# A change to a kernel

A Trainium2 kernel in raw Bass. Each change is traced through the code before it is run; then its result is given, and at the end why.

## The inputs

From the reference program:

~~~python
D_MODEL = 2048
BATCH = 1
SEQ = 256
DEPTH = 2
CTX_LEN = 256
GRID_W = 64
Q_BLOCK = 128
ROPE_THETA = 10000.0
EPS = 1e-6
GQA_HEADS = 8
GQA_KV_HEADS = 2
GQA_GROUP = GQA_HEADS // GQA_KV_HEADS
GQA_HEAD_DIM = 128
GQA_WIDTH = GQA_HEADS * GQA_HEAD_DIM
MLA_HEADS = 8
MLA_NOPE_DIM = 128
MLA_ROPE_DIM = 64
MLA_QK_DIM = MLA_NOPE_DIM + MLA_ROPE_DIM
MLA_V_DIM = 128
MLA_Q_RANK = 512
MLA_KV_RANK = 512
MLA_WIDTH = MLA_HEADS * MLA_V_DIM
D_MIX = GQA_WIDTH + MLA_WIDTH
IN_SIZES = (GQA_WIDTH, GQA_KV_HEADS * GQA_HEAD_DIM, GQA_KV_HEADS * GQA_HEAD_DIM, GQA_WIDTH,
            MLA_Q_RANK, MLA_KV_RANK, MLA_ROPE_DIM, MLA_WIDTH)
D_IN = GQA_WIDTH + 2 * GQA_KV_HEADS * GQA_HEAD_DIM + GQA_WIDTH + MLA_Q_RANK + MLA_KV_RANK + MLA_ROPE_DIM + MLA_WIDTH
DEPTH_2 = 1
CHUNK = 64
Q_BLOCK_2 = 2 * CHUNK
MIX_WIDTH = D_MODEL
ATTN_WIDTH = MIX_WIDTH // 2
ATTN_HEADS = 8
ATTN_HEAD_DIM = ATTN_WIDTH // ATTN_HEADS
LRU_WIDTH = MIX_WIDTH - ATTN_WIDTH
LRU_BLOCKS = 8
CONV_WIDTH = 4
def setup_inputs(seed=0):
    out = dict(first_inputs(seed))
    for name, value in second_inputs(seed + 1).items():
        if name != "x":
            out[name + "_2"] = value
    return out
def setup_inputs(seed=0):
    import zlib
    import numpy as np
    out = dict(_drawn_inputs(seed))
    spreads = {}
    factors = {'b_ada': 5.084,
     'norm_g': 8.0,
     'q_gain': 8.0,
     'k_gain': 8.0,
     'cq_gain': 8.0,
     'ckv_gain': 8.0,
     'conv_b_2': 3.819,
     'lru_b_a_2': 38.438,
     'lru_b_x_2': 8.0,
     'g_attn_out_2': 2.913,
     'g_lru_out_2': 3.094}
    for name, (base, spread) in spreads.items():
        noise = np.random.default_rng([zlib.crc32(name.encode()), seed]).standard_normal(out[name].shape)
        drawn = base * np.exp(spread * noise) if base else spread * noise
        out[name] = __import__('jax').numpy.asarray(drawn.astype(out[name].dtype))
    for name, factor in factors.items():
        out[name] = (out[name] * factor).astype(out[name].dtype)
    return out
~~~

## The kernel

This version passes the check below. Parts that the changes do not touch are left out, as marked.

~~~python
from contextlib import ExitStack
import numpy as np
import concourse.bass as bass
from concourse import mybir
F32 = mybir.dt.float32
F32R = mybir.dt.float32r
U32 = mybir.dt.uint32
ALU = mybir.AluOpType
ACT = mybir.ActivationFunctionType
AX_X = mybir.AxisListType.X
P = 128
D = 2048
DC = D // P
S = 256
# ... lines 15 to 17 left out
HEADS = 8
KV_HEADS = 2
HD = 128
ROPE_D = 64
RANK = 512
RC = RANK // P
SLOTS = 2
HALVES = 4
TILES = 16
PANEL = TILES * P
GRID_W = 64
# ... lines 29 to 31 left out
EARLY = 4
EARLY_STEPS = 2 * TOPK
EARLY_SLOTS = 3
DENSE_SLOTS = 4
# ... lines 36 to 42 left out
CTX, LAT = 0, 1
GQA_SCALE = float(HD) ** -0.5
MLA_SCALE = float(HD + ROPE_D) ** -0.5
COLS = {}
# ... lines 47 to 51 left out
    COLS[_name] = _n
    _n += _w
NCOLS = _n
# ... lines 55 to 59 left out
    _n += _w
NCONSTS = _n
# ... lines 62 to 70 stand in the diff
    panels = [(0, "ada", i) for i in range(DC)]
    for layer in range(DEPTH):
        first = (("k", 2), ("v", 2), ("kr", 1), ("q", 8)) if layer else (("q", 8), ("k", 2), ("v", 2), ("kr", 1))
        for kind, n in first + (("cq", 4), ("ckv", 4), ("g", 16), ("uqr", 1), ("uqn", 2), ("ukn", 2), ("uv", 2), ("out", DC)):
# ... lines 75 to 79 left out
    for kind, n in (("out", DC), ("pq", DC), ("pk", 1), ("u", N_EXP // P)):
        panels += [(2, kind, i) for i in range(n)]
    return panels
def build(nc, panels, ada, xin, cvec, cols_d, consts_d, bada_d, bf_d, peer_u, peer_v, out):
    plan = make_plan()
    ctx = ExitStack()
    with ctx:
        def sb(name, shape, dt=F32):
            return ctx.enter_context(nc.sbuf_tensor(name, shape, dt))
        def sem(name):
            return ctx.enter_context(nc.semaphore(name))
        psum = ctx.enter_context(nc.psum_tensor("psum", [P, 8, 512], F32))
        HL = 0
        HALF = DC * T2
        AR = HL + 2 * HALF
        RING = AR + 10752
        WHL = RING + SLOTS * PANEL
        ADAR = WHL + HALVES * PANEL
# ... lines 98 to 102 left out
        xstore = nc.dram_tensor("xstore", [P, DC * S], F32).ap()
        dots = nc.dram_tensor("dots", [N_EXP * S, 1], F32).ap()
        gstore = nc.dram_tensor("gstore", [P, DC * T2], F32).ap()
        def region(off, *shape):
            n = int(np.prod(shape))
            v = memh[:, off:off + n] if off < AR else memr[:, off - AR:off - AR + n]
            if len(shape) == 2:
                v = v.rearrange("p (a b) -> p a b", a=shape[0])
            if len(shape) == 3:
                v = v.rearrange("p (a b c) -> p a b c", a=shape[0], b=shape[1])
            return v
        def split_view(name, off, *shape):
            return nc.alloc_sbuf_tensor_at(name, [P] + list(shape), F32R, offset=(base_h if off < AR else base_r) + 4 * off)
        first_u = len(plan) - N_EXP // P
# ... lines 117 to 124 stand in the diff
        for j in range(37):
            slot_of[first_1 + j] = ((first_1 % SLOTS, (first_1 + 1) % SLOTS, SPARE)[j % 3])
# ... lines 127 to 129 left out
        for i, s_ in enumerate(slot_of):
# ... lines 131 to 140 left out
        h_hi, h_lo = split_view("h_hi", HL, DC, T2), split_view("h_lo", HL + HALF, DC, T2)
        l_hi, l_lo = split_view("l_hi", HL, DC, S), split_view("l_lo", HL + DC * S, DC, S)
        w_hi = split_view("w_hi", WHL, HALVES, TILES // 2, P)
        w_lo = split_view("w_lo", WHL + HALVES * PANEL // 2, HALVES, TILES // 2, P)
        cols = sb("cols", [P, NCOLS])
        consts = sb("consts", [P, NCONSTS])
        bada = sb("bada", [P, N_ADA])
        bf = sb("bf", [P, 1])
        ones = sb("ones", [P, P])
        eps_t = sb("eps_t", [P, 1])
        mod = sb("mod", [P, N_ADA, 2])
        scl = sb("scl", [P, DC, 2])
        junk = sb("junk", [P, D], mybir.dt.bfloat16)
        sq = sb("sq", [P, 3, T2])
        root1 = junk[:, 0:2 * S].bitcast(F32)
        rt = region(WHL + (HALVES - 1) * PANEL // 2, 2, T2)
# ... lines 157 to 161 left out
        sc = sb("sc", [P, DC, 2])
        stat = sb("stat", [P, 3, 4])
        def col(name, i=0):
            return cols[:, COLS[name] + i:COLS[name] + i + 1]
# ... lines 166 to 171 stand in the diff
        x_in = [sem(f"x_in{i}") for i in range(2)]
        x_out = sem("x_out")
# ... lines 174 to 181 stand in the diff
        hi_ready = sem("hi_ready")
        lo_ready = sem("lo_ready")
        half_used = sem("half_used")
        xh_ready = sem("xh_ready")
        xl_ready = sem("xl_ready")
        modulated = sem("modulated")
# ... lines 188 to 195 stand in the diff
        sq_ready = sem("sq_ready")
        sq_used = sem("sq_used")
        rinv_ready = sem("rinv_ready")
        normed = sem("normed")
        mean_ready = sem("mean_ready")
        y_ready = sem("y_ready")
# ... lines 202 to 240 left out
        setup_done = sem("setup_done")
        stages = []
        totals = dict(out=0, V=0, A=0, N=0, sq=0, ms=0, swap=0, unit=0, head=0, xn=0, ada=0, xh=0, xl=0, md=0, half=0, gate=0)
        split_out = []
        split_of = {}
        outs = []
        ada_after = {}
        gate_slot, gate_use = [], []
        def stage(kind, **kw):
            st = dict(kind=kind, n0=dict(totals), k=len(stages), **kw)
            stages.append(st)
            return st
# ... lines 253 to 281 left out
        def norm(groups):
            st = stage("norm", groups=groups, engines=("pe", "act", "dve"), seam=bool(groups[0].get("summed")))
            for gr in groups:
                gr.update(sq0=totals["sq"], ms=totals["ms"], xn=totals["xn"])
                gr.update(md=totals["md"], xh=totals["xh"])
                if gr.get("summed"):
                    gr["summed"]["sums"] = gr
                totals["sq"] += len(gr["x"]) * (2 if "fused" in gr else 1)
                totals["ms"] += 2 if "fused" in gr else 1
                gr["xl"] = totals["xl"]
                if "hi" in gr:
                    totals["xl"] += len(gr["x"])
                    totals["xn"] += DC // 2 if gr.get("early") else len(gr["x"])
                    totals["xh"] += len(gr["x"])
                    totals["md"] += sum(not dve_modulates(gr, c) for c in range(DC)) if "streams" in gr else 0
            return st
# ... lines 298 to 344 left out
        X = region(AR, DC, T2)
        for layer in range(DEPTH):
# ... lines 347 to 355 left out
            H = region(HL + HALF, DC, T2)
# ... lines 357 to 360 left out
            kn = region(HL + HALF // 2, 8, T2)
# ... lines 362 to 375 stand in the diff
                           "g": (None, lo)}[kind]
                o = dict(x=(h_hi[:, :, t0:T2], h_lo[:, :, t0:T2]), w=T2 - t0, eng="V" if t0 == 0 else "A", act=ACT.Copy)
# ... lines 378 to 381 left out
                turns = [dict(turn=[vT[:, b, P * t:P * t + P] for t in range(4)], after=[outs[-2], outs[-1]],
                              eng="VA"[b], dst=v[:, b, :, :], view="p (t d) -> p t d", act=ACT.Copy)
# ... lines 384 to 462 left out
        X = X[:, :, S:T2]
        H = region(HL + DC * S, DC, S)
        B = HL + HALF
        LXW = S + 3
        lx = region(AR, 8, LXW)
        hs = region(AR, 8, S)
        at = AR + 8 * LXW
# ... lines 470 to 485 left out
        norm([dict(x=[X[:, c, :] for c in range(DC)], w=D, y=[H[:, c, :] for c in range(DC)], summed=summed, fused=True,
                   gain=[("final_g", c) for c in range(DC)], streams=[(slice(0, S), LAT)], a=ADA0[2], **halves)])
# ... lines 488 to 498 left out
        mix = gemm(g, 42, in2)
        mix["mix"] = True
        for p_, o in enumerate(mix["outs"]):
# ... lines 502 to 509 left out
        mixed = stage("mixed", engines=("pe", "act", "dve"))
        mix["groups"] = mixed["groups"] = []
        for first, gain in ((0, "g_attn"), (8, "g_lru")):
# ... lines 513 to 517 left out
        X2, H2 = region(AR, DC, S), region(AR + 4096, DC, S)
# ... lines 519 to 524 left out
        summed = gemm(g, DC, out2)
# ... lines 526 to 528 left out
        norm([dict(x=[X2[:, c, :] for c in range(DC)], w=D, y=[H2[:, c, :] for c in range(DC)],
                   streams=[(slice(0, S), LAT)], a=ADA0[2] + 3 * DC, summed=summed, **halves)])
# ... lines 531 to 536 left out
        add(queries, [dict(turn=[H2[:, 4 * b + j, 0:P] for j in range(4)], eng="VA"[b % 2], act=ACT.Copy,
                           dst=hx[:, 512 * b:512 * b + 512]) for b in range(4)])
# ... lines 539 to 557 left out
        st = gemm(g, N_EXP // P, dense)
# ... lines 559 to 564 left out
        final = stage("final", engines=("pe", "act", "dve"), sq0=totals["sq"])
        stage("store_out", x=X2, engines=("sp",))
        assert totals["ada"] == N_ADA - DC, totals
        for st in stages:
# ... lines 569 to 571 left out
            if st["kind"] == "norm" and "hi" in st["groups"][0]:
                nxt = next(s_ for s_ in stages[st["k"]:] if s_["kind"] == "gemm")
                st["next"], nxt["norm"] = nxt, st
                if st["groups"][0].get("summed"):
# ... lines 576 to 588 stand in the diff
            if me in ("act", "dve") and st.get("seam"):
                upto = 0
            if me != "sp" and "follows" in st or me == "pe" and "after_split" in st:
                upto = 0
            for e in ("pe", "act", "dve"):
                if e != me and ended(e, upto):
                    eng.wait_ge(done[e], ended(e, upto))
            n_in = [sum(s["kind"] == "load_x" and s["part"] == i for s in stages[:st["k"]]) for i in range(2)]
# ... lines 597 to 603 stand in the diff
            if n_out and me in ("act", "dve") and st["kind"] == "gemm":
                eng.wait_ge(x_out, 16 * n_out)
        def bank(n):
            return psum[:, n, :]
# ... lines 608 to 625 left out
        ROPE_SWAPS = (5, 7, 9, 11)
        ROPE_TURNS = (7, 9, 11, 13)
# ... lines 628 to 637 stand in the diff
                s_ = (i - first_u) % DENSE_SLOTS
                sp.dma_start(region(dense_at[s_], PANEL), panels[i]).then_inc(u_in[s_], 16)
            def load_panel(i):
                if slot_of[i] == SPARE:
                    sp.dma_start(spare, panels[i].rearrange("p (a b) -> p a b", b=S)).then_inc(w_in_s[SPARE], 16)
                    return
                sp.dma_start(raw_at(i, PANEL), panels[i]).then_inc(w_in_s[slot_of[i]], 16)
# ... lines 645 to 658 left out
            for st in stages:
# ... lines 660 to 678 left out
                elif st["kind"] == "load_c2":
                    begin(sp, "sp", st)
                    sp.dma_start(cact[:, 0, :], cvec[2:3, :].broadcast_to([P, D])).then_inc(c2_in, 16)
# ... lines 682 to 685 left out
                elif st["kind"] == "store_out":
                    for c in range(0, DC, 4):
# ... lines 688 to 705 stand in the diff
                    upto = min(max(gs) + 1 + ahead, first_u + SLOTS) if gs else nxt
                    if st.get("early"):
                        while nxt < len(plan):
                            if nxt == first_u + SLOTS:
                                sp.wait_ge(out_full, queries["outs"][-1]["n"] + 1)
                            if nxt == first_u + SLOTS + 1:
                                if last_in_slot[5] in split_of:
                                    sp.wait_ge(lo_ready, split_of[last_in_slot[5]]["half"] + 2)
# ... lines 714 to 727 left out
        NSLOT = len(row_at)
# ... lines 729 to 766 left out
        early_in = [sem(f"early_in{i}") for i in range(EARLY_SLOTS)]
        early_used = sem("early_used")
# ... lines 769 to 778 stand in the diff
                    pool.dma_start(adar[:, s_, :], ada[i * 2 + s_]).then_inc(ada_in[s_], 16)
            begin(pool, "pool", early_st)
            for n in range(EARLY):
                pool.wait_ge(idx_ready, n + 1)
                pool.sem_inc(held, 1)
# ... lines 784 to 851 left out
        def pe_inside(pe, st, step):
            for gr in st["inside"]:
                for j, at in enumerate(gr.get("sum_at", ())):
                    if at != step:
                        continue
                    n, w = gr["sq0"] + j, gr["x"][j].shape[-1]
                    if j == 0 and gr["ms"]:
                        pe.wait_ge(rinv_ready, gr["ms"])
                    pe.wait_ge(sq_ready, n + 1)
                    pe.matmul(bank(SUM_BANK)[:, 0:w], ones[:, :], sq[:, n % 2, 0:w], start=j == 0,
                              stop=j == len(gr["x"]) - 1).then_inc(sq_used, 1)
                if gr.get("swap_at") == step:
                    if gr["sw"]:
                        pe.wait_ge(roped, gr["sw"])
                    if gr.get("stat", True):
                        pe.wait_ge(normed, gr["ms"] + 1)
                    else:
                        pe.wait_ge(evac[gr["made"][0]["eng"]], gr["made"][0]["ev"] + 1)
                    pe.matmul(bank(SWAP_BANK)[:, 0:S], con("swap2" if gr["pair"] else "swap", P), gr["rope"],
                              start=True, stop=True).then_inc(swapped, 1)
        def pe_gemm(pe, st):
            def sum_squares(first, end):
# ... lines 874 to 884 left out
                per = len(gr["x"]) // len(st["outs"])
                for j in range(first * per, end * per):
                    n = gr["sq0"] + j
                    if j == 0 and gr["ms"] >= 2:
                        pe.wait_ge(rinv_ready, gr["ms"] - 1)
                    pe.wait_ge(sq_ready, n + 1)
                    pe.matmul(bank(4 + gr["ms"] % 2)[:, 0:w], ones[:, :], sq[:, n % 2, 0:w], start=j == 0,
                              stop=j == len(gr["x"]) - 1).then_inc(sq_used, 1)
# ... lines 893 to 898 stand in the diff
                    pe_dense(pe, st, o)
# ... lines 900 to 915 left out
        def pe_dense(pe, st, o):
# ... lines 917 to 921 left out
            for half in range(2):
# ... lines 923 to 925 left out
                for t in range(2):
                    for c in range(2):
                        kc = 4 * part + 2 * half + c
# ... lines 929 to 931 left out
                ins.then_inc(out_full if half else half_used, 1)
        PAIR_LAG = 4
        def pe_pair(pe, first, second, chunks):
            for o in (first, second):
# ... lines 936 to 957 stand in the diff
                prev = outs[o["n"] - banks]
            if o["n"] >= banks and "dense" not in prev:
                pe.wait_ge(evac[prev["eng"]], prev["ev"] + 1)
            if "turn" in o:
                for p_ in o.get("after", []):
                    pe.wait_ge(evac[p_["eng"]], p_["ev"] + 1)
# ... lines 964 to 991 left out
        def pe_stats(pe, gr, first=0, end=None):
            w = gr["x"][0].shape[-1]
            if gr["ms"] >= 2 and first == 0:
                pe.wait_ge(rinv_ready, gr["ms"] - 1)
            for j in range(first, len(gr["x"]) if end is None else end):
                n = gr["sq0"] + j
                pe.wait_ge(sq_ready, n + 1)
                pe.matmul(bank(4 + gr["ms"] % 2)[:, 0:w], ones[:, :], sq[:, n % 2, 0:w], start=j == 0,
                          stop=j == len(gr["x"]) - 1).then_inc(sq_used, 1)
# ... lines 1001 to 1066 left out
                    for c in range(3):
                        pe_squares2(pe, 1, 3 * (p_ - LY0 - 6) + c)
# ... lines 1069 to 1090 stand in the diff
                if not gr.get("early") and not gr.get("summed"):
# ... lines 1092 to 1094 left out
        def pe_attend(pe, st):
# ... lines 1096 to 1153 left out
        def pe_final(pe, st):
# ... lines 1155 to 1172 left out
                    squares(2 * c2 - 3)
            for c in range(DC - 4, DC):
# ... lines 1175 to 1187 stand in the diff
            if g < first_u:
                return spare if slot_of[g] == SPARE else raw_at(g, TILES, P), w_in_s[slot_of[g]], 16 * (use_of[g] + 1)
            n, s_ = divmod(g - first_u, DENSE_SLOTS)
# ... lines 1191 to 1212 left out
        def act_half(act, o, i):
            m = o["half"] + i
            slot, loaded, count = raw_panel(o["g"])
            act.wait_ge(loaded, count)
            if m >= HALVES:
                last = m - HALVES
                if last % 2:
                    act.wait_ge(out_full, split_out[last // 2]["n"] + 1)
                else:
                    act.wait_ge(half_used, last // 2 + 1)
            a, hi, _ = half_views(slot, m, i)
            act.activation(hi, a, ACT.Copy).then_inc(hi_ready, 1)
        def dve_half(dve, o, i):
            m = o["half"] + i
            dve.wait_ge(hi_ready, m + 1)
            a, hi, lo_ = half_views(raw_panel(o["g"])[0], m, i)
            dve.tensor_tensor(lo_, a, hi.bitcast(F32), ALU.subtract).then_inc(lo_ready, 1)
# ... lines 1230 to 1319 left out
        def act_squares(act, gr):
            for j, x in enumerate(gr["x"]):
                n = gr["sq0"] + j
                if n >= 2:
                    act.wait_ge(sq_used, n - 1)
                act.activation(sq[:, n % 2, 0:x.shape[-1]], x, ACT.Square).then_inc(sq_ready, 1)
# ... lines 1326 to 1336 left out
        def act_root(act, gr, chain):
            if "fused" in gr:
                act_roots(act, gr, chain)
                return
            act.wait_ge(sq_used, gr["sq0"] + len(gr["x"]))
            if gr["ms"] >= 2:
                act.wait_ge(normed, gr["ms"] - 1)
            w = gr["x"][0].shape[-1]
# ... lines 1345 to 1360 stand in the diff
                if not gr.get("early") and not gr.get("summed"):
# ... lines 1362 to 1618 left out
        def act_final(act, st, chain):
# ... lines 1620 to 1630 left out
            act.activation(fin_rinv, fin_rinv, ACT.Exp, scale=-0.5).then_inc(fin_root, 1)
        @block.scalar
        def _(act):
            link = [0]
            def chain(ins):
                link[0] += 1
                ins.then_inc(act_link, 1)
# ... lines 1638 to 1660 stand in the diff
            both = a < ADA0[1] + 2 * DC
            for v_, m in ((0, CTX), (1, LAT)) if both else ((1 if a < ADA0[2] else 0, LAT),):
                chain(dve.tensor_tensor_reduce(junk[:, :], w, cact[:, v_, :], 1.0, 0.0, ALU.mult, ALU.add,
# ... lines 1664 to 1683 stand in the diff
                dve.scalar_tensor_tensor(scl[:, :, v_], mod[:, a:a + DC, v_], 1.0, cols[:, gc:gc + DC], ALU.add, ALU.mult)
        def dve_gemm(dve, st, chain):
# ... lines 1686 to 1764 left out
            def remainder(gr, j):
                dve.wait_ge(xh_ready, gr["xh"] + j + 1)
                dve.tensor_tensor(gr["lo"][j], gr.get("y", gr["x"])[j], gr["hi"][j].bitcast(F32),
                                  ALU.subtract).then_inc(xl_ready, 1)
# ... lines 1769 to 1774 left out
                    dve.tensor_tensor(r2, bank(4 + (gr["ms"] + 1) % 2)[:, 0:w], r, ALU.mult).then_inc(mean_ready, 1)
# ... lines 1776 to 1818 left out
                dve.tensor_scalar(sv[:, 1:2], sv[:, 0:1], -u["scale"], None, ALU.mult).then_inc(max_ready, 1)
# ... lines 1820 to 1828 left out
            def remainder(h):
                x, hi, lo_, n = st["split"][h]
                dve.wait_ge(xh_ready, n + 1)
                dve.tensor_tensor(lo_, x, hi.bitcast(F32), ALU.subtract).then_inc(y_split, 1)
# ... lines 1833 to 1883 left out
            def scaled(c):
                y = Y[:, gr["first"] + c, :]
                dve.scalar_tensor_tensor(y, y, col(gr["gain"], c), rinv2, ALU.mult, ALU.mult).then_inc(xn_ready, 1)
            def remainder(c):
                dve.wait_ge(xh_ready, gr["xh"] + c + 1)
                dve.tensor_tensor(m_lo[:, gr["first"] + c, :], Y[:, gr["first"] + c, :],
                                  m_hi[:, gr["first"] + c, :].bitcast(F32), ALU.subtract).then_inc(xl_ready, 1)
# ... lines 1891 to 2098 left out
        def _(dve):
            link = [0]
            def chain(ins):
                link[0] += 1
                ins.then_inc(dve_link, 1)
                dve.wait_ge(dve_link, link[0])
# ... lines 2105 to 2116 stand in the diff
    k = w.shape[0]
    return w[:, oc * P:oc * P + P].reshape(k // P, P, P).transpose(1, 0, 2)
def _rope_tables(dim):
    rows = S // GRID_W
    row = np.repeat(np.arange(rows, dtype=np.float32), GRID_W)
    col = np.tile(np.arange(GRID_W, dtype=np.float32), rows)
# ... lines 2123 to 2125 left out
    c, s_ = np.cos(ang).T, np.sin(ang).T
# ... lines 2127 to 2132 left out
    c, s_ = _rope_tables(HD)
    put("cos", c), put("sin", s_)
    c, s_ = _rope_tables(ROPE_D)
# ... lines 2136 to 2145 left out
def _arrays(i):
# ... lines 2147 to 2151 left out
    panels = []
    for layer in range(DEPTH):
        w = f["w_in"][layer]
        part = {n: w[:, a:b] for n, (a, b) in c1.items()}
# ... lines 2156 to 2161 left out
        part["ukn"] = ukv[:, :, :HD].reshape(RANK, HEADS * HD)
        part["uv"] = ukv[:, :, HD:].reshape(RANK, HEADS * HD)
# ... lines 2164 to 2170 stand in the diff
                panels.append(_panel(part[kind], out_chunk(n)))
# ... lines 2172 to 2176 left out
    part = {"q": w[:, 0:1024], "k": w[:, 1024:2048], "v": w[:, 2048:3072], "f": np.tile(w[:, 3072:3080], (1, 16)),
            "lx": w[:, 3080:4104], "ly": w[:, 4104:5128], "out": f["w_out_2"][0], "pq": f["peer_w_q_2"][0]}
    for _, kind, n in [p for p in make_plan() if p[0] == 2]:
# ... lines 2180 to 2188 left out
        else:
            panels.append(_panel(part[kind], out_chunk(n) if kind == "out" else n))
# ... lines 2191 to 2196 stand in the diff
    cvec = np.stack([f["c_ctx"], f["c"][0], f["c_2"][0]])
    cols = np.zeros((P, NCOLS), np.float32)
# ... lines 2199 to 2206 left out
    return dict(panels=panels, ada=ada, xin=xin, cvec=cvec, cols=cols, consts=_consts(), bada=bada,
                bf=np.tile(f["b_f_2"].reshape(HEADS, 1), (P // HEADS, 1)), peer_u=f["peer_u_2"][0], peer_v=f["peer_v_2"][0])
def kernel(**inputs):
# ... lines 2210 to 2213 left out
    for name, a in _arrays(inputs).items():
        a = np.ascontiguousarray(a)
        arrays[f"in_{name}_dram"] = a
        args.append(nc.dram_tensor(f"in_{name}_dram", a.shape, mybir.dt.from_np(a.dtype), kind="ExternalInput").ap())
# ... lines 2218 to 2222 left out
~~~

## The check

Each version is built for the chip and then run in the instruction-level simulator with its race detector on. The run must end, and the outputs must be finite and agree with the reference within bounds. A version can fail by a data race, a semaphore race, a deadlock, NaN or inf, wrong values, a read of memory that it has not written, or a refusal by the build. The simulator fills memory that was never written with NaN and refuses most reads of bytes that still belong to an earlier tile.

## Change 1, to the kernel above

~~~diff
--- before.py
+++ after.py
@@ -62,9 +62,10 @@
 ADA = [3 * DC] * DEPTH + [6 * DC]
 ADA0 = [0, 3 * DC, 6 * DC]
 N_ADA = sum(ADA)
-X_AFTER = 4
-SCALE_SLOTS = 5
-SHIFT_SLOTS = 4
+X_PARTS = 4
+PAIR_AFTER = 3
+def shift_by_columns(c):
+    return c % 4 == 3
 def out_chunk(i):
     return (i + DC // 2) % DC
 def make_plan():
@@ -117,8 +118,15 @@
         first_2 = next(i for i, p in enumerate(plan) if p[0] == 2)
         ring_at = [RING, RING + PANEL, ADAR, ADAR + PANEL, CACT, CACT + PANEL]
         dense_at = [RING, RING + PANEL, AR + 6144, CACT + D]
-        scale_at = [HL + D * (1 + i) for i in range(SCALE_SLOTS)]
-        shift_at = [ADAR, ADAR + D, HL + 6 * D, HL + 7 * D]
+        S0, T0, T1, X0, X1 = ADAR, ADAR + D, AR + 8192, AR, AR + D
+        H2, H3, L2, L3 = HL + 2 * D, HL + 3 * D, HL + HALF + 2 * D, HL + HALF + 3 * D
+        scale_at = [S0, H2, H3, S0, H2, H3, S0, H2, X0, H3, S0, H3, X0, S0, X0, S0]
+        shift_at = [T0, T1, L2, L3, T0, T1, L2, L3, T0, T1, L3, T0, T1, X1, T0, T1]
+        turned_over = {X0: 4, X1: 8}
+        def before_in(at, c):
+            return max((i for i in range(c) if at[i] == at[c]), default=None)
+        def uses_in(at, c):
+            return at[:c + 1].count(at[c])
         slot_of = [None] * DC + [i % SLOTS if i < first_2 else (i - first_2 + SLOTS) % len(ring_at) for i in range(DC, first_u)]
         first_1 = next(i for i, p in enumerate(plan) if p[0] == 1)
         SPARE = len(ring_at)
@@ -166,6 +174,10 @@
         def con(name, w):
             return consts[:, CONSTS[name]:CONSTS[name] + w]
         ident = con("ident", P)
+        cols_in = sem("cols_in")
+        x0_in = [sem(f"x0_in{i}") for i in range(X_PARTS)]
+        scl_ready = sem("scl_ready")
+        shift_ready = sem("shift_ready")
         const_in = sem("const_in")
         cvec_in = sem("cvec_in")
         cvec_ready = sem("cvec_ready")
@@ -174,8 +186,6 @@
         adak_used = sem("adak_used")
         sc_ready = sem("sc_ready")
         adak_ready = sem("adak_ready")
-        adak_row = sem("adak_row")
-        adak_col = sem("adak_col")
         c2_in = sem("c2_in")
         g_out = [sem(f"g_out{i}") for i in range(5)]
         g_in = sem("g_in")
@@ -188,8 +198,8 @@
         w_in_s = [sem(f"w_in{i}") for i in range(len(ring_at) + 1)]
         u_in = [sem(f"u_in{i}") for i in range(DENSE_SLOTS)]
         ada_in = [sem(f"ada_in{i}") for i in range(2)]
-        scale_in = [sem(f"scale_in{i}") for i in range(SCALE_SLOTS)]
-        shift_in = [sem(f"shift_in{i}") for i in range(SHIFT_SLOTS)]
+        scale_in = {at: sem(f"scale_in{i}") for i, at in enumerate(dict.fromkeys(scale_at))}
+        shift_in = {at: sem(f"shift_in{i}") for i, at in enumerate(dict.fromkeys(shift_at))}
         ada_used = sem("ada_used")
         out_full = sem("out_full")
         evac = {"V": sem("evac_dve"), "A": sem("evac_act")}
@@ -362,14 +372,14 @@
             vm = region(HL + HALF + HALF // 2, 8, 4, P)
             both = ((slice(0, S), CTX), (slice(S, T2), LAT))
             if layer == 0:
-                stage("load_x", x=X, src="xin", part=0, engines=("sp",))
-                stage("mods", chunks=DC, engines=("pe", "act", "dve"))
-                totals["ada"] += DC
-            stage("scale", g="norm_g", gi=layer * DC, a=ADA0[layer], streams=(CTX, LAT), engines=("dve",), seam=layer > 0)
-            norm([dict(x=[X[:, c, :] for c in range(DC)], w=D, y=[(H if layer else X)[:, c, :] for c in range(DC)],
-                       hi=[h_hi[:, c, :] for c in range(DC)], lo=[h_lo[:, c, :] for c in range(DC)],
-                       streams=both, a=ADA0[layer], early=layer == 0,
-                       summed=layer and summed)])
+                opening = stage("first", x=X, hi=h_hi, lo=h_lo, streams=both, engines=("pe", "act", "dve"))
+                for name, n in (("ada", DC), ("sq", DC), ("ms", 1), ("xh", DC), ("xl", DC), ("md", DC)):
+                    totals[name] += n
+            else:
+                stage("scale", g="norm_g", gi=layer * DC, a=ADA0[layer], streams=(CTX, LAT), engines=("dve",), seam=True)
+                norm([dict(x=[X[:, c, :] for c in range(DC)], w=D, y=[H[:, c, :] for c in range(DC)],
+                           hi=[h_hi[:, c, :] for c in range(DC)], lo=[h_lo[:, c, :] for c in range(DC)],
+                           streams=both, a=ADA0[layer], summed=summed)])
             def in_proj(p, at, q=q, k=k, vT=vT, v=v, kr=kr, cq=cq, ckv=ckv, lo=lo):
                 _, kind, i = p
                 dst, t0 = {"q": (q, lo), "k": (k, 0), "v": (vT, 0), "kr": (kr, 0), "cq": (cq, lo), "ckv": (ckv, 0),
@@ -576,13 +586,15 @@
                     st["groups"][0]["summed"]["feeds"] = nxt
                 st["groups"][0]["rt"] = sq[:, 2, :]
                 nxt["ahead"], nxt["paired"] = 4, True
-                if st["groups"][0].get("early"):
-                    stages[st["k"] - 2]["next"] = nxt
-        early = [gr for st in stages if st["kind"] == "norm" for gr in st["groups"] if gr.get("early")]
+        opened = next(s_ for s_ in stages if s_["kind"] == "gemm")
+        opening["next"], opened["norm"], opened["ahead"], opened["opened"] = opened, opening, 4, True
         stages_norm1 = [st for st in stages if st["kind"] == "norm"][1]
         def ended(e, k):
             return sum(e in s["engines"] for s in stages[:k])
         def begin(eng, me, st):
+            if "opened" in st and me != "sp":
+                eng.wait_ge(const_in, 32)
+                return
             upto = st["norm"]["k"] if me == "pe" and "norm" in st else st.get("after", st["k"])
             if "upto" in st and (me == "pe" or me in ("act", "dve") and "choose" in st):
                 upto = st["upto"]
@@ -597,7 +609,7 @@
             n_out = sum(s["kind"] == "store_x" for s in stages[:st["k"]])
             n_g = sum(s["kind"] == "load_g" for s in stages[:st["k"]])
             for i in range(2):
-                if n_in[i] and (st["kind"] == "norm" and me in ("dve", "act") or st["kind"] == "mods" and me == "act"):
+                if n_in[i] and (st["kind"] == "norm" and me in ("dve", "act")):
                     eng.wait_ge(x_in[i], 16 * n_in[i])
             if n_g and me == "dve" and st["kind"] == "attend":
                 st["gates_in"] = 16 * n_g
@@ -628,10 +640,8 @@
         block = ctx.enter_context(nc.Block())
         @block.sync
         def _(sp):
-            sp.dma_start(cols[:, :], cols_d).then_inc(const_in, 16)
-            sp.dma_start(consts[:, :], consts_d).then_inc(const_in, 16)
-            sp.dma_start(bada[:, :], bada_d).then_inc(const_in, 16)
-            sp.dma_start(bf[:, :], bf_d).then_inc(const_in, 16)
+            sp.dma_start(cols[:, :], cols_d).then_inc(cols_in, 16)
+            sp.dma_start(bada[:, :], bada_d).then_inc(cols_in, 16)
             last_out = {o["g"]: o["n"] + 1 for o in outs if o["g"] is not None}
             nxt, nout = 0, 0
             def load_u(i):
@@ -688,18 +698,28 @@
                         sp.wait_ge(fin_scaled, c + 4)
                         sp.dma_start(out.rearrange("p (c t) -> p c t", c=DC)[:, c:c + 4, :], st["x"][:, c:c + 4, :]).then_inc(x_out, 16)
                         nout += 1
-                elif st["kind"] == "mods":
-                    while nxt < DC:
-                        if nxt >= SCALE_SLOTS:
-                            sp.wait_ge(adak_used, nxt - SCALE_SLOTS + 1)
-                        sp.dma_start(region(scale_at[nxt % SCALE_SLOTS], PANEL), panels[nxt]).then_inc(scale_in[nxt % SCALE_SLOTS], 16)
-                        nxt += 1
-                        if nxt == DC - 4:
-                            for i in range(SLOTS):
-                                load_panel(DC + i)
-                        if nxt == X_AFTER:
-                            sp.dma_start(stages[0]["x"], xin.rearrange("p (c t) -> p c t", c=DC)).then_inc(x_in[0], 16)
-                    nxt += SLOTS
+                elif st["kind"] == "first":
+                    per = DC // X_PARTS
+                    for i in range(X_PARTS):
+                        sp.dma_start(st["x"][:, per * i:per * i + per, :],
+                                     xin.rearrange("p (c t) -> p c t", c=DC)[:, per * i:per * i + per, :]).then_inc(x0_in[i], 16)
+                    load_panel(DC)
+                    for c in range(DC):
+                        used = before_in(scale_at, c)
+                        if used is not None:
+                            sp.wait_ge(adak_used, used + 1)
+                        elif scale_at[c] in turned_over:
+                            sp.wait_ge(xl_ready, turned_over[scale_at[c]])
+                        sp.dma_start(region(scale_at[c], PANEL), panels[c]).then_inc(scale_in[scale_at[c]], 16)
+                        if c == 1:
+                            load_panel(DC + 1)
+                        if c == 3:
+                            sp.dma_start(consts[:, :], consts_d).then_inc(const_in, 16)
+                            sp.dma_start(bf[:, :], bf_d).then_inc(const_in, 16)
+                        if c in (12, 14):
+                            sp.wait_ge(lo_ready, c - 10)
+                            load_panel(DC + c // 2 - 4)
+                    nxt = DC + 4
                 elif st["kind"] == "gemm":
                     gs = [o["g"] for o in st["outs"] if o["g"] is not None]
                     ahead = len(ring_at) if max(gs, default=0) + 1 >= first_2 else SLOTS
@@ -769,10 +789,15 @@
         held, held_dve = sem("held"), sem("held_dve")
         @block.gpsimd
         def _(pool):
-            for a in range(DC):
-                if a >= SHIFT_SLOTS:
-                    pool.wait_ge(ada_used, a - SHIFT_SLOTS + 1)
-                pool.dma_start(region(shift_at[a % SHIFT_SLOTS], D), ada[a]).then_inc(shift_in[a % SHIFT_SLOTS], 16)
+            pool.wait_ge(x0_in[X_PARTS - 2], 16)
+            for c in range(DC):
+                used = before_in(shift_at, c)
+                if used is not None:
+                    pool.wait_ge(ada_used, used + 1)
+                elif shift_at[c] in turned_over:
+                    pool.wait_ge(xl_ready, turned_over[shift_at[c]])
+                pool.dma_start(region(shift_at[c], D), ada[c]).then_inc(shift_in[shift_at[c]], 16)
+            pool.wait_ge(adak_used, DC)
             with pool.Fori(DC // 2, (N_ADA - DC) // 2) as i:
                 for s_ in range(2):
                     pool.wait_ge(ada_used, i * 2 + (s_ - 1))
@@ -893,6 +918,10 @@
             if st.get("paired"):
                 pe_pair(pe, st["outs"][0], st["outs"][1], st["norm"]["groups"][0]["xl"])
             for p_, o in enumerate(st["outs"]):
+                if p_ < 2 and "opened" in st:
+                    if "step" in o:
+                        pe_inside(pe, st, o["step"])
+                    continue
                 if p_ < 2 and st.get("paired"):
                     continue
                 if "dense" in o:
@@ -936,22 +965,24 @@
                 if o["n"] >= 4:
                     pe.wait_ge(evac[outs[o["n"] - 4]["eng"]], outs[o["n"] - 4]["ev"] + 1)
             for step in range(DC + PAIR_LAG):
-                for o, kc in ((first, step), (second, step - PAIR_LAG)):
-                    if not 0 <= kc < DC:
-                        continue
-                    half, c = divmod(kc, TILES // 2)
-                    m = o["half"] + half
-                    if c == 0:
-                        pe.wait_ge(lo_ready, m + 1)
-                    if o is first:
-                        pe.wait_ge(xl_ready, chunks + kc + 1)
-                    wh, wl = w_hi[:, m % HALVES, c, :], w_lo[:, m % HALVES, c, :]
-                    xh, xl = o["x"]
-                    for j, (w_, x_) in enumerate(((wh, xh), (wh, xl), (wl, xh))):
-                        ins = pe.matmul(bank(o["bank"])[:, 0:o["w"]], w_, x_[:, kc, :],
-                                        start=kc == 0 and j == 0, stop=kc == DC - 1 and j == 2)
-                    if c == TILES // 2 - 1:
-                        ins.then_inc(out_full if half else half_used, 1)
+                pe_pair_step(pe, first, second, chunks, step)
+        def pe_pair_step(pe, first, second, chunks, step):
+            for o, kc in ((first, step), (second, step - PAIR_LAG)):
+                if not 0 <= kc < DC:
+                    continue
+                half, c = divmod(kc, TILES // 2)
+                m = o["half"] + half
+                if c == 0:
+                    pe.wait_ge(lo_ready, m + 1)
+                if o is first:
+                    pe.wait_ge(xl_ready, chunks + kc + 1)
+                wh, wl = w_hi[:, m % HALVES, c, :], w_lo[:, m % HALVES, c, :]
+                xh, xl = o["x"]
+                for j, (w_, x_) in enumerate(((wh, xh), (wh, xl), (wl, xh))):
+                    ins = pe.matmul(bank(o["bank"])[:, 0:o["w"]], w_, x_[:, kc, :],
+                                    start=kc == 0 and j == 0, stop=kc == DC - 1 and j == 2)
+                if c == TILES // 2 - 1:
+                    ins.then_inc(out_full if half else half_used, 1)
         def pe_output(pe, o, chunks=None, split=None):
             banks = o.get("banks", 4)
             if o["n"] >= banks:
@@ -1069,22 +1100,26 @@
         def pe_mixed(pe, st):
             for c in (6, 7):
                 pe_squares2(pe, 1, c)
-        ada_row = region(HL, D)[0:2, :]
-        def pe_mods(pe, st):
-            gr, = early
+        def pe_first(pe, st):
+            def condition(at, sem_, full, c, b):
+                pe.wait_ge(sem_[at[c]], 16 * uses_in(at, c))
+                w = region(at[c], TILES, P)
+                for kc in range(DC):
+                    ins = pe.matmul(bank(b)[:, 2 * c:2 * c + 2], w[:, kc, :], sc[:, kc, :], start=kc == 0, stop=kc == DC - 1,
+                                    skip_group_check=True)
+                ins.then_inc(full, 1)
+            for c in range(DC):
+                pe.wait_ge(sq_ready, c + 1)
+                pe.matmul(bank(4), ones[:, :], sq[:, c % 2, :], start=c == 0, stop=c == DC - 1).then_inc(sq_used, 1)
             pe.wait_ge(sc_ready, 1)
-            for kc in range(DC):
-                pe.wait_ge(scale_in[kc % SCALE_SLOTS], 16 * (kc // SCALE_SLOTS + 1))
-                for b in range(4):
-                    ins = pe.matmul(bank(b)[0:2, :], sc[:, kc, :], region(scale_at[kc % SCALE_SLOTS] + 512 * b, 512),
-                                    start=kc == 0, stop=kc == DC - 1)
-                ins.then_inc(adak_used, 1)
-                if 5 <= kc < 9:
-                    pe_stats(pe, gr, 4 * kc - 20, 4 * kc - 16)
-            pe.wait_ge(adak_row, 4)
-            for c in range(DC):
-                ins = pe.transpose(bank(6)[:, 2 * c:2 * c + 2], ada_row[:, P * c:P * c + P], ident[0:2, 0:2])
-            ins.then_inc(adak_col, 1)
+            first, second = st["next"]["outs"][0:2]
+            for step in range(DC + PAIR_LAG + PAIR_AFTER):
+                if step < DC:
+                    condition(scale_at, scale_in, adak_used, step, 6)
+                    if shift_by_columns(step):
+                        condition(shift_at, shift_in, shift_ready, step, 7)
+                if step >= PAIR_AFTER:
+                    pe_pair_step(pe, first, second, 0, step - PAIR_AFTER)
         def pe_norm(pe, st):
             gs = st["groups"]
             def stats(gr):
@@ -1175,13 +1210,13 @@
                 squares(c)
         @block.tensor
         def _(pe):
-            pe.wait_ge(const_in, 64)
             pe.wait_ge(setup_done, 3)
             for st in stages:
                 if "pe" in st["engines"]:
                     begin(pe, "pe", st)
-                    {"gemm": pe_mix if "mix" in st else pe_gemm, "mixed": pe_mixed, "norm": pe_norm, "mods": pe_mods, "attend": pe_attend, "peer": pe_peer, "final": pe_final}[st["kind"]](pe, st)
+                    {"gemm": pe_mix if "mix" in st else pe_gemm, "mixed": pe_mixed, "norm": pe_norm, "first": pe_first, "attend": pe_attend, "peer": pe_peer, "final": pe_final}[st["kind"]](pe, st)
                     pe.drain().then_inc(done["pe"], 1)
+        bada1 = sb("bada1", [P, DC])
         lam_t = sb("lam_t", [P, 2, 8])
         fm = sb("fm", [P, S])
         def raw_panel(g):
@@ -1345,16 +1380,26 @@
             r = gr.get("rt", rt[:, gr["ms"] % 2, :])[:, 0:w]
             chain(act.activation(r, bank(4 + gr["ms"] % 2)[:, 0:w], ACT.Ln, bias=eps_t[:, :], scale=1.0 / gr["w"]))
             act.activation(r, r, ACT.Exp, scale=-0.5).then_inc(rinv_ready, 1)
-        def act_mods(act, st, chain):
+        def act_first(act, st, chain):
             act.preload_act_table_set("natural_log_exp_and_others")
-            for gr in early:
-                act_squares(act, gr)
-                act_root(act, gr, chain)
-            for j in range(4):
-                act_half(act, st["next"]["outs"][j // 2], j % 2)
-            act.wait_ge(adak_used, DC)
-            for b in range(4):
-                act.activation(ada_row[:, 512 * b:512 * b + 512], bank(b)[0:2, :], ACT.Copy).then_inc(adak_row, 1)
+            act.wait_ge(sq_used, DC)
+            r = sq[:, 2, :]
+            chain(act.activation(r, bank(4), ACT.Ln, bias=eps_t[:, :], scale=1.0 / D))
+            act.activation(r, r, ACT.Exp, scale=-0.5).then_inc(rinv_ready, 1)
+            for c in range(DC):
+                if c < 2:
+                    act_half(act, st["next"]["outs"][0], c)
+                x = st["x"][:, c, :]
+                act.wait_ge(y_ready, c + 1)
+                act.wait_ge(scl_ready, c + 1)
+                act.wait_ge(ada_used, c + 1)
+                for s_, v_ in st["streams"]:
+                    ins = act.activation(x[:, s_], x[:, s_], ACT.Identity, bias=mod[:, c, v_:v_ + 1], scale=scl[:, c, v_:v_ + 1])
+                ins.then_inc(modulated, 1)
+                act.wait_ge(modulated, c + 1)
+                act.activation(st["hi"][:, c, :], x, ACT.Copy).then_inc(xh_ready, 1)
+                if 1 <= c < 3:
+                    act_half(act, st["next"]["outs"][1], c - 1)
         def act_norm(act, st, chain):
             gs = st["groups"]
             def squares(gr):
@@ -1638,23 +1683,23 @@
                 act.wait_ge(act_link, link[0])
             for i in range(2):
                 act.dma_start(cact[:, i, :], cvec[i:i + 1, :].broadcast_to([P, D])).then_inc(cvec_in, 16)
+            act.wait_ge(setup_done, 3)
+            act.wait_ge(cols_in, 32)
+            act.activation(sc[:, :, :].rearrange("p a b -> p (a b)"), cols[:, COLS["cvec"]:COLS["cvec"] + 2 * DC],
+                           ACT.Silu).then_inc(sc_ready, 1)
             act.wait_ge(cvec_in, 32)
             act.activation(cact, cact, ACT.Silu).then_inc(cvec_ready, 1)
-            act.wait_ge(setup_done, 3)
-            act.wait_ge(const_in, 64)
-            act.activation(sc[:, :, :].rearrange("p a b -> p (a b)"), cols[:, COLS["cvec"]:COLS["cvec"] + 2 * DC],
-                           ACT.Silu).then_inc(sc_ready, 1)
             for st in stages:
                 if "act" in st["engines"]:
                     begin(act, "act", st)
-                    {"gemm": act_mix if "mix" in st else act_gemm, "mixed": act_mixed, "norm": act_norm, "mods": act_mods, "attend": act_attend,
+                    {"gemm": act_mix if "mix" in st else act_gemm, "mixed": act_mixed, "norm": act_norm, "first": act_first, "attend": act_attend,
                      "peer": act_peer, "final": act_final}[st["kind"]](act, st, chain)
                     act.drain().then_inc(done["act"], 1)
         def ada_chunk(dve, n, chain):
             a = n if n < DC else n + DC
             if n < DC:
-                dve.wait_ge(shift_in[n % SHIFT_SLOTS], 16 * (n // SHIFT_SLOTS + 1))
-                w = region(shift_at[n % SHIFT_SLOTS], D)
+                dve.wait_ge(shift_in[shift_at[n]], 16 * uses_in(shift_at, n))
+                w = region(shift_at[n], D)
             else:
                 dve.wait_ge(ada_in[n % 2], 16 * ((n - DC) // 2 + 1))
                 w = adar[:, n % 2, :]
@@ -1664,20 +1709,46 @@
                                                mod[:, a, m:m + 1]))
             ns = slice(0, 2) if both else slice(1, 2)
             dve.tensor_scalar(mod[:, a, ns], mod[:, a, ns], bada[:, a:a + 1], None, ALU.add).then_inc(ada_used, 1)
-        def dve_mods(dve, st, chain):
-            for a in range(st["chunks"]):
-                ada_chunk(dve, a, chain)
-                if a >= DC - 4:
-                    for gr in early:
-                        dve.wait_ge(rinv_ready, gr["ms"] + 1)
-                        r = gr["rt"]
-                        for c in range(4 * (a - DC + 4), 4 * (a - DC + 5)):
-                            dve.tensor_tensor(gr["y"][c], gr["x"][c], r, ALU.mult).then_inc(y_ready, 1)
-                if a >= DC - 4:
-                    dve_half(dve, st["next"]["outs"][(a - DC + 4) // 2], a % 2)
-            dve.wait_ge(adak_col, 1)
-            dve.tensor_tensor(mod[:, DC:2 * DC, :], bank(6)[:, 0:2 * DC].rearrange("p (c s) -> p c s", s=2),
-                              bada[:, DC:2 * DC].unsqueeze(2).broadcast_to([P, DC, 2]), ALU.add)
+        def dve_first(dve, st, chain):
+            for c in range(DC):
+                x = st["x"][:, c, :]
+                if c % (DC // X_PARTS) == 0:
+                    dve.wait_ge(x0_in[c // (DC // X_PARTS)], 16)
+                if c >= 2:
+                    dve.wait_ge(sq_used, c - 1)
+                dve.tensor_tensor(sq[:, c % 2, :], x, x, ALU.mult).then_inc(sq_ready, 1)
+            chain(dve.tensor_scalar(bada1[:, :], bada[:, DC:2 * DC], 1.0, None, ALU.add))
+            dve.wait_ge(cvec_ready, 1)
+            def scaled(c):
+                x = st["x"][:, c, :]
+                dve.tensor_tensor(x, x, sq[:, 2, :], ALU.mult).then_inc(y_ready, 1)
+            def remainder(c):
+                dve.wait_ge(xh_ready, c + 1)
+                dve.tensor_tensor(st["lo"][:, c, :], st["x"][:, c, :], st["hi"][:, c, :].bitcast(F32),
+                                  ALU.subtract).then_inc(xl_ready, 1)
+            for c in range(DC):
+                if shift_by_columns(c):
+                    dve.wait_ge(shift_ready, c // 4 + 1)
+                    dve.tensor_scalar(mod[:, c, :], bank(7)[:, 2 * c:2 * c + 2], bada[:, c:c + 1], None,
+                                      ALU.add).then_inc(ada_used, 1)
+                else:
+                    ada_chunk(dve, c, chain)
+                dve.wait_ge(adak_used, c + 1)
+                dve.tensor_scalar(scl[:, c, :], bank(6)[:, 2 * c:2 * c + 2], bada1[:, c:c + 1], col("norm_g", c),
+                                  ALU.add, ALU.mult).then_inc(scl_ready, 1)
+                if c == 0:
+                    dve.wait_ge(rinv_ready, 1)
+                    scaled(0)
+                if c + 1 < DC:
+                    scaled(c + 1)
+                if 0 < c < 5:
+                    dve_half(dve, st["next"]["outs"][(c - 1) // 2], (c - 1) % 2)
+                if c >= 2:
+                    remainder(c - 2)
+            dve.wait_ge(y_ready, DC)
+            dve.sem_inc(normed, 1)
+            remainder(DC - 2)
+            remainder(DC - 1)
         def dve_scale(dve, st, chain):
             a, gc = st["a"] + DC, COLS[st["g"]] + st["gi"]
             for v_ in st["streams"]:
@@ -2105,12 +2176,11 @@
             dve.memset(ones[:, :], 1.0).then_inc(setup_done, 1)
             dve.memset(eps_t[:, :], EPS).then_inc(setup_done, 1)
             dve.memset(one_t[:, :], 1.0).then_inc(setup_done, 1)
-            dve.wait_ge(const_in, 64)
-            dve.wait_ge(cvec_ready, 1)
+            dve.wait_ge(cols_in, 32)
             for st in stages:
                 if "dve" in st["engines"]:
                     begin(dve, "dve", st)
-                    {"mods": dve_mods, "scale": dve_scale, "mixed": dve_mixed, "gemm": dve_mix if "mix" in st else dve_gemm, "norm": dve_norm, "attend": dve_attend,
+                    {"first": dve_first, "scale": dve_scale, "mixed": dve_mixed, "gemm": dve_mix if "mix" in st else dve_gemm, "norm": dve_norm, "attend": dve_attend,
                      "peer": dve_peer, "final": dve_final}[st["kind"]](dve, st, chain)
                     dve.drain().then_inc(done["dve"], 1)
 def _panel(w, oc):
@@ -2164,7 +2234,7 @@
         part["out"] = f["w_out"][layer]
         for _, kind, n in [p for p in make_plan() if p[0] == layer]:
             if kind == "ada":
-                panels.append(f["w_ada"][0][n * P:n * P + P, D:2 * D])
+                panels.append(_panel(f["w_ada"][0][:, D:2 * D], n))
             elif kind in ("uqr", "uqn", "ukn"):
                 panels.append(np.concatenate([_panel(part[kind], 4 * n + o) for o in range(4)], axis=1))
             elif kind == "out":
@@ -2191,6 +2261,9 @@
     panels = np.stack([p.reshape(P, PANEL) for p in panels])
     ada = np.concatenate([np.ascontiguousarray(w.T).reshape(-1, P, D) for w in
                           (f["w_ada"][0][:, :D], f["w_ada"][0][:, 2 * D:], f["w_ada"][1], f["w_ada_2"][0])])
+    for c in range(DC):
+        if shift_by_columns(c):
+            ada[c] = _panel(f["w_ada"][0][:, 0:D], c).reshape(P, D)
     bada = np.concatenate([f["b_ada"].reshape(-1), f["b_ada_2"].reshape(-1)]).reshape(N_ADA, P).T
     x = np.concatenate([f["ctx"][0], f["x"][0]], axis=0)
     xin = x.T.reshape(DC, P, T2).transpose(1, 0, 2).reshape(P, DC * T2)
~~~

### Trace

1. The diff, hunk by hunk.
 - Constants: X_PARTS=4, PAIR_AFTER=3, and shift chunks 3, 7, 11, 15 taken "by columns".
 - Slots: `scale_at` and `shift_at` become 16-entry tables over ADAR, h_hi, h_lo, X and AR+8192.
 - Semaphores: cols_in, x0_in, scl_ready, shift_ready added; adak_row, adak_col dropped; scale_in and shift_in keyed by address.
 - Stages: load_x, mods, scale and norm of layer 0 become "first"; totals bumped by hand; `begin` shortened for the opened gemm.
 - SP and Pool: new load loops. PE: `pe_pair_step` and `pe_first` (banks 4, 6, 7, 0, 1). ACT: `act_first`. DVE: `dve_first`, `bada1`.
 - Host: ada panels become `_panel` layouts.

2. Addresses. HALF = 16·512 = 8192, AR = 16384, RING = 27136. H2 = hi chunks 8..11, H3 = hi 12..15, L2 and L3 the same in lo, X0 = x chunks 0..3, X1 = x 4..7. T1 = AR+8192..AR+10240, below RING = AR+10752. S0 and T0 are the two adar slots.

3. Does a scale panel outlive its host bytes? H2 is last used at c=7, and ACT writes hi 8 after `act.wait_ge(scl_ready, c + 1)` = 9. That follows DVE's `dve.wait_ge(adak_used, c + 1)` = 9, so PE has read panel 7. H3 is last used at c=11, and hi 12 needs adak_used 13. X0 is reloaded at c=8 after xl_ready 4, when remainders 0..3 have read x and ACT's Copies precede them through xh_ready. Each slot's bytes are free when rewritten.

4. Shift slots. L2 is last used at c=6 and L3 at c=10; DVE writes lo 8 at loop c=10 and lo 12 at c=14, and it read the row panels itself, waiting through `chain` after each such read. Column panels 3 and 7 in L3 are read by PE, and DVE waits for `shift_ready` (1, 2) before it raises ada_used. X1 (c=13) waits for xl_ready 8. Reloads wait for `ada_used >= used+1`. One DMA is in flight per slot semaphore, and `16 * uses_in` counts it.

5. Handover to the Fori. `pool.wait_ge(adak_used, DC)` frees S0. At i=8 the s_=1 load waits for ada_used 16, past shift 14 in T0. That closes.

6. Deadlock over the loops? PE step 3 does conditions 0..3 first, then pair step 0, which wants lo_ready 1 and xl_ready 1. DVE gives lo_ready 1 at c=1 and remainder(0) at c=2, needing no adak_used above 3. Generally PE step s wants xl_ready s-2, given by remainder(s-3) at c=s-1, which needs adak_used s; already given. DVE c=3 wants shift_ready 1, raised at step 3 before the pair step. The second output at step 7 wants lo_ready 3, from `dve_half` at c=3, whose hi_ready 3 ACT gives after chunk 1. SP at c=12 and c=14 waits for lo_ready 2 and 4, given at c=2 and c=4. There is no cycle.

7. Panels: 16 and 17 take ring slots 0 and 1; at c=12 panel 18 (12//2-4=2) refills slot 0, and at c=14 panel 19 refills slot 1, each after both halves were split. `nxt = DC + 4` matches.

8. Counters. sq_ready, sq_used, y_ready, modulated, xh_ready and xl_ready rise by 16, rinv_ready and normed by 1; totals add 16 for ada, sq, xh, xl and md, and 1 for ms. xn_ready is not raised and xn is not added. x_in[0] loses its opening DMA, and n_in loses the load_x stage with it.

9. Moved loads and waits. consts and bf raise const_in to 32, awaited by all three engines before the opened gemm. ACT and DVE wait for cols_in 32 before cols or bada; PE reads sc only after sc_ready. `ones` and `eps_t` stand under setup_done 3.

10. The opened gemm skips the done waits. Its evacuations may overwrite X, but out_full of output 0 needs xl_ready 16 and all conditions, so every read of X, X0, X1 and T1 precedes it.

11. Values. `_panel` gives [k, kc, m], so the matmul sums over kc into [m, 2], CTX then LAT as in sc. The scale is (ada + bada + 1)·norm_g, with bada1 chained. The shift is column sum + bada. These match the old formulas.

12. Host slice `ada[c] = _panel(...).reshape(P, D)` has matching shape. bada1 is 64 bytes per partition.

13. PSUM groups. Each condition starts and stops before the next. start clears the bank's bits, not its data, so finished columns in banks 6 and 7 survive.

14. Are accesses to bank 6 ordered between engines? PE writes `bank(b)[:, 2 * c:2 * c + 2]` with b=6 for every c and raises adak_used. DVE then reads `bank(6)[:, 2 * c:2 * c + 2]` into scl. Nothing in `condition` waits for scl_ready; it waits only for scale_in.
 - Start: after adak_used 1, PE may begin c=1 as soon as H2 is loaded, while DVE reads columns 0:2.
 - Middle: PE's pair step at step 7 waits for xl_ready 5, which follows DVE's scl read of chunk 6. PE's step 8 therefore follows read 6, but read 7 waits for adak_used 8 from step 7 and has no edge to step 8. Write c+1 and read c stay unordered.
 - Last: write 15 against read 14, the same.
 The columns are disjoint, but all 128 partitions of one bank are touched. The Trainium skill's PSUM page says TensorE and VectorE in one bank and quadrant at once raise a collision even at disjoint columns, and asks for semaphores by bank and quadrant.

15. Bank 7: the read of shift 3 at DVE c=3 against PE's write 7. Step 7 follows pair step 3 at step 6, which waits for xl_ready 4, given at c=5. This one is ordered. Bank 4 is read by ACT after all 16 sums; PE does not write it again before xl_ready 16.

16. The left-out lines include any use of `stages_norm1`, whose index [1] now names a later norm since layer 0's is gone, and what `act_gemm` and `dve_gemm` do without "paired". They cannot be decided here.

17. Weighing. Slots, counters, waits and arithmetic close. What remains is bank 6: fifteen pairs of a PE write and a DVE read of one bank with no order, present on every schedule. Whether the detector counts disjoint columns of a bank is the uncertainty. The index shift is a lesser, unseen risk. The forecast is a PSUM bank conflict reported as a data race in the opening stage.

Verdict before the run: it fails with a data race (chance of passing: 45 in 100).

### Result

The version failed with a data race.

~~~text
PsumBankConflict: PSUM bank conflict (core 0): DVE READ(psum) and the earlier PE WRITE(psum) both use PSUM bank 6, partitions 0-31, and nothing orders them: the earlier instruction is PE instruction #64 and engine DVE is only synchronized with PE instructions through #32.
Prior Instruction I-3160 :  PE Matmult out=[dt.float32@psum_set+3076:[[4096, 128], [1, 2]]] in=[dt.float32@sc_set+30:[[32, 128], [1, 2]], dt.float32@memh_set+8064:[[16384, 128], [1, 128]]] start_tensor_calc=False stop_tensor_calc=True tile_size=(128, 128) tile_position=(0, 0)  update:S[adak_used]++1
Current Instruction I-23530 : DVE TensorScalarPtr wait:S[adak_used]>=1 out=[dt.float32@scl_set:[[32, 128], [1, 2]]] in=[dt.float32@psum_set+3072:[[4096, 128], [1, 2]], dt.float32@bada1_set:[[16, 128], [1, 1]], dt.float32@cols_set:[[228, 128], [1, 1]]] op0=AluOpType.add reverse0=False op1=AluOpType.mult reverse1=False apply_transpose=False is_tensor_scalar_addr=False is_scalar_tensor_tensor=False is_tensor_tensor_scan=False negate_second_output=False  update:S[scl_ready]++1
~~~

## Trying a fix

Step 14 found this. In the message, DVE reads chunk 0 at 3072 after `adak_used` 1, so through PE #32; PE #64 ends chunk 2 at 3076. PE must wait for `scl_ready` before every reuse of bank 6; that wait also guards bank 7.

~~~diff
--- before.py
+++ after.py
@@ -1116,4 +1116,6 @@
             for step in range(DC + PAIR_LAG + PAIR_AFTER):
                 if step < DC:
+                    if step:
+                        pe.wait_ge(scl_ready, step)
                     condition(scale_at, scale_in, adak_used, step, 6)
                     if shift_by_columns(step):
~~~

Write c now follows scale read c-1, and the shift reads before it in DVE order, so banks 6 and 7 are never shared unordered. No cycle arises: read c-1 needs only conditions of step c-1 and remainders up to c-4. No count or space changes. What remains are faults the first one hid, in left-out lines: the gemm branches without `paired`, the `stages_norm1` index, and users of constants loaded later. Chance of passing: 73 in 100.

The patched version deadlocked.

~~~text
DeadlockException: Deadlock detected!
simulate(): machine quiescent with 52 timeline(s) still parked — deadlock:
  core 0 I-20190: parked on SemWait { wait: SyncWait { sync_type: semaphore, id: 135, ant_name: Some("w_in6"), wait_mode: sem_ge_imm, wait_value: Some(16), wait_reg: None }, receive_overhead_ns: 4 }
  core 0 I-247: parked on SemWait { wait: SyncWait { sync_type: semaphore, id: 162, ant_name: Some("xn_ready"), wait_mode: sem_ge_imm, wait_value: Some(32), wait_reg: None }, receive_overhead_ns: 0 }
  core 0 I-25310: parked on SemWait { wait: SyncWait { sync_type: semaphore, id: 123, ant_name: Some("hi_ready"), wait_mode: sem_ge_imm, wait_value: Some(111), wait_reg: None }, receive_overhead_ns: 7 }
  core 0 I-25312: parked on DeviceAcquire { device: Engine { engine: DVE, component: WAIT_STAGE }, role: OTHER, parts: DeviceParts { mask: 65535, mode: 0 } }
[cut]
~~~

### A second try, on top of the first

The bank conflict is gone; a deadlock that it hid shows. The message, cut, has `w_in6` short of 16: the `SPARE` slot's first load. `slot_of[first_1 + j]` first puts layer 1's third panel there; `hi_ready` 111 is likely its first half. Another timeline waits for `xn_ready` 32, likely SP before that load. The change removed layer 0's norm stage but kept `stages_norm1 = [...][1]`. That named layer 1's norm; now it names the norm behind `X = X[:, :, S:T2]`. `xn` starts at 0 and layer 1's norm adds 16, so 32 is the end of the next norm, which needs layer 1's panels: a circle, the risk of step 16. The index must name layer 1's norm, now the first in the list; this line alone gives that.

~~~diff
--- before.py
+++ after.py
@@ -589,5 +589,5 @@
         opened = next(s_ for s_ in stages if s_["kind"] == "gemm")
         opening["next"], opened["norm"], opened["ahead"], opened["opened"] = opened, opening, 4, True
-        stages_norm1 = [st for st in stages if st["kind"] == "norm"][1]
+        stages_norm1 = [st for st in stages if st["kind"] == "norm"][0]
         def ended(e, k):
             return sum(e in s["engines"] for s in stages[:k])
~~~

With index 0 the list gives the same stage as before the change, and its `xn` is counted from the new totals, so the wait likely falls to 16, which layer 1's norm raises by itself. The opening and all of layer 0 already ran without a report. Still open are layer 1 and the layers after it, above all a literal count in a left-out line that assumes the opening norm's old share of `xn`. Chance of passing: 85 in 100.

The patched version passed the check.

The pass confirms both patches together; the patched version was not run on a chip. They cure both faults; PE loses its lead over DVE's scale reads. Bank 7 was already in order, as step 15 shows, so the new wait adds nothing there. "read c-1 needs only" conditions and remainders is false: shift loads and `hi_ready` count too. Who waits on `stages_norm1`, and "all of layer 0 already ran", were guesses at left-out lines; the pass supports the first.

## Why change 1 failed

The first fault is as the trace and the first try have it. The rule comes from the message and the Trainium skill's PSUM page: two engines must not touch one bank × quadrant unordered, even at disjoint columns. That page measures wrong data and an error where such accesses overlap in time, so on a chip the read could return wrong data. Before change 1, DVE read bank 6 once in the opening, after `adak_col` followed all the transposes.

The second fault's rule is one of lists: a position names another stage once an earlier entry is gone. Before the change, layer 0's own norm stood first, so `[1]` reached the stage that was meant. A load that waits for a stage which itself needs that load can never start, on a chip as in the simulator. The edit of that index alone turned the deadlock into a pass, which bears this out; the lines that use `stages_norm1` are left out.

The trace in hindsight. The forecast of a data race was right, and step 14 decided it. The doubt whether the detector counts disjoint columns of a bank is settled: it does.

Step 17 is false in "fifteen pairs of a PE write and a DVE read": write 1 is unordered with read 0, write 2 with reads 0 and 1, write 3 with reads 0 to 2, and writes 4 to 15 with one read each, 18 in all. The reported pair is one of the three left out.

Step 17 is also false in "Slots, counters, waits and arithmetic close" and in what remains being bank 6. Step 16 had rightly named the `stages_norm1` index as open. The first message did not reach it; the second run deadlocked, and the patched version passed once the index was 0. The change carried a second fault, which the race hid.

To carry over. When a change turns one PSUM result into per-chunk results that another engine reads while PE goes on, check that each PE write to a bank × quadrant is ordered after the other engine's earlier reads there and before its later ones, by a wait or a chain of waits, whatever columns they use. When a change removes a stage, check every place that picks a stage by its position.
